# A change to a kernel

A Trainium2 kernel in raw Bass. Each change is traced through the code before it is run; then its result is given, and at the end why.

## The inputs

From the reference program:

~~~python
D_MODEL = 1024
BATCH = 1
SEQ = 256
DEPTH = 4
CHUNK = 64
QBLOCK = 128
ROPE_THETA = 10000.0
EPS = 1e-6
N_MIXERS = 3
N_A = (DEPTH + 2) // 3
N_B = (DEPTH + 1) // 3
N_C = DEPTH // 3
A_WIDTH = D_MODEL
CONV_WIDTH = 3
B_HEADS = 16
B_HEAD_DIM = 64
B_WIDTH = B_HEADS * B_HEAD_DIM
IDX_HEADS = 8
IDX_DIM = 64
IDX_ROPE_DIM = 32
TOPK_MAX = 256
B_IN_COLS = 4 * B_WIDTH + IDX_HEADS * IDX_DIM + IDX_DIM + IDX_HEADS
C_HEADS = 16
C_Q_LORA = 384
C_KV_LORA = 256
C_NOPE = 64
C_ROPE = 32
C_V = 64
C_QK = C_NOPE + C_ROPE
C_WIDTH = C_HEADS * C_V
C_IN_COLS = C_Q_LORA + C_KV_LORA + C_ROPE + C_WIDTH
DEPTH_2 = 2
N_MIXERS_2 = 2
EXPAND = 2
D_INNER = EXPAND * D_MODEL
POOL_WINDOWS = (2, 4, 8, 16)
N_POOL_GROUPS = len(POOL_WINDOWS)
POOL_GROUP_DIM = D_INNER // N_POOL_GROUPS
SB_HEADS = 16
SB_QK_DIM = 64
SB_V_DIM = D_INNER // SB_HEADS
SB_QK_WIDTH = SB_HEADS * SB_QK_DIM
Q_BLOCK = 128
RMS_EPS = 1e-6
N_POOL_LAYERS = (DEPTH_2 + 1) // 2
N_SB_LAYERS = DEPTH_2 // 2
def setup_inputs(seed=0):
    out = dict(first_inputs(seed))
    for name, value in second_inputs(seed + 1).items():
        if name != "x":
            out[name + "_2"] = value
    return out
def setup_inputs(seed=0):
    import zlib
    import numpy as np
    out = dict(_drawn_inputs(seed))
    spreads = {}
    factors = {'b_norm': 2.781,
     'b_q_norm': 8.0,
     'b_k_norm': 8.0,
     'c_norm': 8.0,
     'c_q_lat_norm': 8.0,
     'c_kv_lat_norm': 8.0,
     'c_q_norm': 8.0,
     'c_k_norm': 8.0,
     'norm_g_2': 4.042,
     'pool_scale_2': 7.192,
     'norm_f_2': 2.712}
    for name, (base, spread) in spreads.items():
        noise = np.random.default_rng([zlib.crc32(name.encode()), seed]).standard_normal(out[name].shape)
        drawn = base * np.exp(spread * noise) if base else spread * noise
        out[name] = __import__('jax').numpy.asarray(drawn.astype(out[name].dtype))
    for name, factor in factors.items():
        out[name] = (out[name] * factor).astype(out[name].dtype)
    return out
~~~

## The kernel

This version passes the check below. Parts that the changes do not touch are left out, as marked.

~~~python
from contextlib import ExitStack
import numpy as np
import concourse.bass as bass
from concourse import mybir
F32 = mybir.dt.float32
F32R = mybir.dt.float32r
I32 = mybir.dt.int32
ACT = mybir.ActivationFunctionType
ALU = mybir.AluOpType
ds = bass.ds
P = 128
D = 1024
T = 256
NK = D // P
NT = T // P
# ... lines 16 to 26 left out
A0, B0, C0, A1, P0, S0, END = 0, 10, 22, 36, 46, 62, 78
G_A, G_CW, G_CB, G_B, G_C, G_N2, G_NF = 0, 16, 64, 80, 88, 96, 112
G_QL, G_KVL, G_BQ, G_BK, G_CQ, G_CK, G_PS = 120, 123, 125, 126, 127, 128, 129
# ... lines 30 to 33 left out
def shape_constants():
# ... lines 35 to 38 left out
    for col, block, half, used in ((C_RB, 64, 32, 64), (C_RI, 64, 16, 32)):
# ... lines 40 to 56 left out
    count = np.stack([1.0 / np.minimum(np.arange(T) + 1, w) for w in (2, 4, 8, 16)]).astype(np.float32)
# ... lines 58 to 61 left out
        self.eng, self.sem, self.n, self.reg, self.per = eng, sem, 0, None, 0
# ... lines 63 to 74 left out
def build(nc, a, out):
    ctx = ExitStack()
    with ctx:
# ... lines 78 to 90 left out
        xh, xl = put("xh", [P, NK, T], F32R), put("xl", [P, NK, T], F32R)
# ... lines 92 to 96 left out
        arena = put("arena", [P, 48, T])
# ... lines 98 to 107 left out
        grow = at("grow", [P, 2, P], F32, arena_at + 22 * tile_bytes)
        vB = at("vB", [P, NT, 1024], F32, arena_at + 16 * tile_bytes)
        vC = at("vC", [P, NT, 1024], F32, arena_at + 32 * tile_bytes)
        vS = at("vS", [P, NT, 2048], F32, arena_at + 16 * tile_bytes)
# ... lines 112 to 116 left out
        count = at("count", [P, 4 * T], F32, arena_at + 43 * tile_bytes)
        cst = put("cst", [P, C_COLS])
        ident, ones, tri = (cst[:, c:c + P] for c in (C_ID, C_ONE, C_TRI))
        rotB, rotI = cst[:, C_RB:C_RB + P], cst[:, C_RI:C_RI + P]
# ... lines 121 to 141 left out
        acc = ctx.enter_context(nc.psum_tensor("acc", [P, 4, 512], F32))
        aux = ctx.enter_context(nc.psum_tensor("aux", [P, 4, 512], F32))
        sems = {}
        def sem(name):
            if name not in sems:
                sems[name] = ctx.enter_context(nc.semaphore(name))
            return sems[name]
        landed = [sem("landed0"), sem("landed1")]
# ... lines 150 to 152 left out
        def acc_tile(s, n):
            return acc[:, 2 * s + n // 2, (n % 2) * T:(n % 2) * T + T]
        def logit_buf(h):
# ... lines 156 to 162 stand in the diff
            shapes[u] = (3, 384)
        POOL_UNITS = [("x", 0), ("z", 0), ("x", 1), ("mix", 0), ("z", 1), ("x", 2), ("mix", 1), ("z", 2), ("x", 3),
                      ("mix", 2), ("z", 3), ("mix", 3)]
        for i, (kind, g) in enumerate(POOL_UNITS):
            if kind == "mix":
                shapes[P0 + i] = (4, 512)
        for first in (A0 + 8, B0 + 10, C0 + 12, A1 + 8):
            shapes[first] = shapes[first + 1] = (4, 1024)
        for first in (P0 + 12, S0 + 12):
            for u in range(first, first + 4):
                shapes[u] = (4, 1024)
        def unit_shape(u):
            return shapes.get(u, (8, 512))
# ... lines 176 to 181 stand in the diff
            eng.wait_ge(lo_ready, 2 * u - 2)
        @block.sync
        def _(sp):
            def load(u, pieces):
                if u >= 2:
                    free_slot(sp, u)
                for dst, src in pieces:
                    sp.dma_start(dst, src).then_inc(landed[u % 2], 16)
            def slot(u, k, c):
                return raw[u % 2][:, 0:k * c].rearrange("p (k c) -> p k c", k=k)
            def rows(w, k0, k, c0, c):
                return w.rearrange("(k p) c -> p k c", p=P)[:, k0:k0 + k, c0:c0 + c]
            def plain(u, w, k0, c0):
                k, c = unit_shape(u)
                if k % 4 == 0:
                    cuts = [(i * k // 4, k // 4, 0, c) for i in range(4)]
                else:
                    cuts = [(0, k, i * c // 4, c // 4) for i in range(4)]
                load(u, [(slot(u, k, c)[:, ka:ka + kn, ca:ca + cn], rows(w, k0 + ka, kn, c0 + ca, cn))
                         for ka, kn, ca, cn in cuts])
            def conv_layer(u0, j):
                src = a["a_w_in"][j].rearrange("(k p) (s c) -> s p k c", p=P, s=4)
                def step(b, f, guard):
                    dst = slot(b, 8, 512)
                    if guard is not None:
                        sp.wait_ge(lo_ready, guard)
                    for s in range(4):
# ... lines 209 to 215 stand in the diff
                    for b in range(2):
                        step(b, b, 2 * (u0 + b) - 2)
                with sp.Fori(1, 4) as i:
                    for b in range(2):
                        step(b, i * 2 + b, i * 4 + 2 * (u0 + b) - 2)
                for h in range(2):
                    plain(u0 + 8 + h, a["a_w_out"][j], 4 * h, 0)
            def small_inputs(first):
                rows = ((G_A, "a_norm", 16), (G_CW, "a_conv_w", 48), (G_CB, "a_conv_b", 16), (G_B, "b_norm", 8),
                        (G_C, "c_norm", 8), (G_N2, "norm_g_2", 16), (G_NF, "norm_f_2", 8),
                        (G_QL, "c_q_lat_norm", 3), (G_KVL, "c_kv_lat_norm", 2))
                for col, name, c in rows[:1] if first else rows[1:]:
                    sp.dma_start(grow[col:col + c, 0, :], a[name].rearrange("(n c) -> n c", c=P))\
                        .then_inc(sem("a_norm_in" if first else "grow_in"), 16)
# ... lines 230 to 236 left out
                for dst, src in others:
                    sp.dma_start(dst, src).then_inc(sem("grow_in"), 16)
            sp.dma_start(cst[:, :], a["constants"]).then_inc(sem("cst_in"), 16)
            for t in range(NT):
                sp.dma_start(xrow[:, t, :], a["x"][0, t * P:(t + 1) * P, :]).then_inc(sem("x_in"), 16)
            sp.wait_ge(sem("grow_clear"), 1)
# ... lines 243 to 245 left out
            plain(B0, w, 0, 4096)
            u, dst = B0 + 1, slot(B0 + 1, 8, 136)
            load(u, [(dst[:, :, 0:64], rows(w, 0, 8, 4608, 64)), (dst[:, :, 64:128], rows(w, 0, 8, 4608, 64)),
                     (dst[:, 0:4, 128:136], rows(w, 0, 4, 4672, 8)), (dst[:, 4:8, 128:136], rows(w, 4, 4, 4672, 8))])
            for n in range(8):
                plain(B0 + 2 + n, w, 0, 512 * n)
            for h in range(2):
# ... lines 253 to 260 stand in the diff
            for n in range(4):
                plain(C0 + 8 + n, a["c_w_uq"][0], 0, 384 * n)
# ... lines 263 to 276 stand in the diff
            for t in range(NT):
                sp.wait_ge(sem("row_ready"), 2 * t + 2)
                sp.dma_start(out[0, t * P:(t + 1) * P, :], yrow[:, t, :]).then_inc(sem("stored"), 16)
            sp.wait_ge(sem("stored"), 16 * NT)
        @block.scalar
        def _(act):
            me = Chain(act, sem("act_chain"))
            A = nc.scalar.activation
            def split_half(b, lo, hi):
# ... lines 286 to 291 stand in the diff
                        act.wait_ge(unit_done, u - 1)
                    split_half(u % 2, 0, cut)
                if 1 in part:
                    split_half(u % 2, cut, end)
            def renorm(m, gain):
                if gain is not None:
                    for n in range(NK):
                        act.wait_ge(sem("x_ready"), 4 * m + n // 2 + 1)
                        A(xh[:, n, :], xT[:, n, :], ACT.Copy, scale=G[:, gain + n:gain + n + 1])\
# ... lines 301 to 310 left out
            def y_high(count, dst, src):
                act.wait_ge(sem("y_ready"), count)
                A(dst, src, ACT.Copy).then_inc(sem("yh_ready"), 1)
            y_count = [0]
            def conv_layer(u0, m):
                cgS, zr, sz, yA = (arena[:, n, :] for n in (10, 12, 14, 17))
                def step(b, i, j, u):
                    act.wait_ge(unit_done, u + 1)
                    A(cgS, acc_tile(b, 1), ACT.Copy).then_inc(sem("cg_ready"), 1)
                    act.wait_ge(landed[b], i * 64 + 64 * (u0 // 2 + 2))
                    split_half(b, 0, SLOT // 2)
                    act.wait_ge(sem("zr_ready"), ky + j + 1)
                    A(sz, zr, ACT.Silu).then_inc(sem("sz_ready"), 1)
                    split_half(b, SLOT // 2, SLOT)
                    act.wait_ge(sem("y_ready"), y0 + j + 1)
                    A(yh[:, ds(j, 1), :], yA, ACT.Copy).then_inc(sem("yh_ready"), 1)
# ... lines 327 to 350 left out
            def take_heads(u, rows, squares, t, gain):
# ... lines 352 to 354 left out
                A(arena[rows, t:t + 4, :], src, ACT.Copy, scale=G[rows, gain:gain + 1]).then_inc(sem("qk_raw"), 1)
            def head_root(n, dst):
                act.wait_ge(sem("hms_ready"), n)
                A(dst, mean, ACT.Sqrt).then_inc(sem("hsd_ready"), 1)
# ... lines 359 to 361 left out
            ALL, K4, Q4, K64 = slice(0, P), slice(64, 96), slice(0, 96), slice(0, 64)
# ... lines 363 to 379 left out
            A(ident16[:, :], ident[0:HEADS, 0:HEADS], ACT.Copy).then_inc(sem("sel_ready"), 1)
            def values(v, u, n, s):
                act.wait_ge(unit_done, u + 1)
                for t in range(NT):
                    A(v[:, t, 512 * n:512 * n + 512], acc[:, 2 * s + t, :], ACT.Copy,
                      scale=rT[:, 4 + t:5 + t]).then_inc(sem("v_ready"), 1)
# ... lines 386 to 391 left out
            def silu(t, n, count):
                act.wait_ge(sem("z_raw"), count)
                A(arena[:, t:t + n, :], arena[:, t:t + n, :], ACT.Silu).then_inc(sem("z_ready"), 1)
# ... lines 395 to 425 left out
            def latents(u, n0, count):
                act.wait_ge(unit_done, u + 1)
                for n in range(n0, n0 + count):
                    gain = G_QL + n if n < 3 else G_KVL + n - 3
                    A(yh[:, n, :], acc_tile(u % 2, n - n0), ACT.Copy, scale=G[:, gain:gain + 1])\
                        .then_inc(sem("lath_ready"), 1)
                src = acc[:, 2 * (u % 2):2 * (u % 2) + 2, :].rearrange("p b (n t) -> p (b n) t", n=2)
                A(arena[:, 8 + n0:8 + n0 + count, :], src[:, 0:count, :], ACT.Square).then_inc(sem("lat_sq"), 1)
# ... lines 434 to 443 stand in the diff
            split(C0 + 4)
            silu(44, 4, 4)
            split(C0 + 5)
            act.wait_ge(sem("lr_ready"), 1)
            for n in range(4):
# ... lines 449 to 451 left out
                for t in range(NT):
                    ins = A(vC[:, t, 256 * n:256 * n + 256], aux[:, 0, T * t:T * t + T], ACT.Copy,
                            scale=cf[:, LFAC + 2 + t:LFAC + 3 + t])
                ins.then_inc(sem("v_ready"), 1)
                src = acc[K64, 2 * (n % 2):2 * (n % 2) + 2, :].rearrange("p b (n t) -> p (b n) t", n=2)
# ... lines 457 to 477 left out
            for i, (kind, g) in enumerate(POOL_UNITS):
                if kind == "x":
                    split(P0 + i + 2)
                elif kind == "z":
                    act.wait_ge(sem("z_raw"), 4 + g + 1)
                    A(arena[:, 39:43, :], arena[:, 39:43, :], ACT.Silu).then_inc(sem("z_ready"), 1)
                    split(P0 + i + 2)
                else:
                    y_count[0] += 1
                    dst = (yh if g < 2 else y2h)[:, 4 * (g % 2):4 * (g % 2) + 4, :]
                    y_high(y_count[0], dst, arena[:, 39:43, :])
                    split(P0 + i + 2)
                if (kind, g) in (("z", 0), ("mix", 0), ("mix", 1), ("mix", 2)):
                    n = g + (kind == "mix")
                    act.wait_ge(sem("pooled"), n + 1)
                    A(ph[:, :, :], pad[2][:, :, 16:16 + T], ACT.Copy).then_inc(sem("ph_ready"), 1)
            split(P0 + 14)
            split(P0 + 15)
# ... lines 496 to 503 left out
            silu(32, 4, 9)
            split(S0 + 6)
            values(vS, S0 + 5, 0, 1)
# ... lines 507 to 515 stand in the diff
                    me.link(A(l, z, ACT.Abs))
                    me.link(A(l, l, ACT.Exp, scale=-1.0))
                    A(l, l, ACT.Ln, bias=1.0).then_inc(sem("ln_ready"), 1)
# ... lines 519 to 524 left out
                if i >= 3:
                    h = i - 3
                    y_count[0] += 1
# ... lines 528 to 535 stand in the diff
            renorm(6, None)
            root(6)
            act.wait_ge(sem("rt_ready"), 7)
            for t in range(NT):
                for c in range(2):
                    act.wait_ge(sem("out_psum"), 2 * t + c + 1)
                    A(yrow[:, t, 512 * c:512 * c + 512], acc[:, 2 * t + c, :], ACT.Copy,
                      scale=rT[:, 4 + t:5 + t]).then_inc(sem("row_ready"), 1)
        @block.vector
        def _(dve):
            me = Chain(dve, sem("dve_chain"))
            V = nc.vector
            TT, TS, STT = V.tensor_tensor, V.tensor_scalar, V.scalar_tensor_tensor
            def split_half(b, lo, hi):
                TT(wlo[b][:, lo:hi], raw[b][:, lo:hi], whi[b][:, lo:hi].bitcast(F32), ALU.subtract)\
                    .then_inc(lo_ready, 1)
            def split(u, part=(0, 1)):
                cut, end = half_cut(u)
                if 0 in part:
                    dve.wait_ge(hi_ready, 2 * u + 1)
                    split_half(u % 2, 0, cut)
                if 1 in part:
                    dve.wait_ge(hi_ready, 2 * u + 2)
                    split_half(u % 2, cut, end)
            def renorm(m, gain):
                if m == 0:
                    dve.wait_ge(sem("x_psum"), 1)
                for c in range(5):
                    if c < 4:
                        if m and c < 3:
                            dve.wait_ge(sem("out_bank"), 3 * (m - 1) + c + 1)
                        elif m:
                            dve.wait_ge(unit_done, (A0, B0, C0, A1, P0, S0, END)[m])
                        dst = xT[:, 2 * c:2 * c + 2, :]
                        src = aux[:, c, :].rearrange("p (n t) -> p n t", n=2)
                        if m == 0:
                            V.tensor_copy(dst, src).then_inc(sem("x_ready"), 1)
                        else:
                            TT(dst, src, dst, ALU.add).then_inc(sem("x_ready"), 1)
# ... lines 575 to 584 left out
            def factor(m, square=False, spread=True):
# ... lines 586 to 595 left out
                if square:
                    TT(r2[:, :], r[:, :], r[:, :], ALU.mult).then_inc(sem("r2_ready"), 1)
# ... lines 598 to 600 left out
            def take(u, t, name, scale=None, s=None):
                dve.wait_ge(unit_done, u + 1)
                for c in range(2):
                    src, dst = two(acc[:, 2 * (u % 2 if s is None else s) + c, :]), arena[:, t + 2 * c:t + 2 * c + 2, :]
                    if scale is None:
                        ins = TT(dst, src, rb, ALU.mult)
                    else:
                        ins = STT(dst, src, scale, rb, ALU.mult, ALU.mult)
                ins.then_inc(sem(name), 1)
            dve.wait_ge(sem("ga_psum"), 1)
# ... lines 611 to 618 left out
            def conv_layer(u0, j2, k):
                cgS, u0t, zr, bgr, sz, c1, g, yA = (arena[:, n, :] for n in (10, 11, 12, 13, 14, 15, 16, 17))
                w0 = G_CW + 24 * j2
                def col(n, j):
                    return G[:, ds(j + n, 1)]
                def step(b, j, u):
                    dve.wait_ge(unit_done, u + 1)
                    TT(zr, acc_tile(b, 3), r[:, :], ALU.mult).then_inc(sem("zr_ready"), 1)
                    dve.wait_ge(sem("cg_ready"), j + (8 * k + 1))
                    TT(u0t, cgS, acc_tile(b, 2), ALU.mult).then_inc(sem("u0_ready"), 1)
                    TT(bgr, acc_tile(b, 0), r[:, :], ALU.mult).then_inc(sem("acc_free"), 1)
                    dve.wait_ge(hi_ready, u * 2 + 5)
                    split_half(b, 0, SLOT // 2)
                    dve.wait_ge(sem("u_ready"), j + (8 * k + 1))
                    me.link(TS(c1, upad[:, 2:T + 2], col(w0 + 16, j), col(G_CB + 8 * j2, j), ALU.mult, ALU.add))
                    me.link(STT(c1, upad[:, 1:T + 1], col(w0 + 8, j), c1, ALU.mult, ALU.add))
                    me.link(STT(c1, upad[:, 0:T], col(w0, j), c1, ALU.mult, ALU.add))
                    dve.wait_ge(hi_ready, u * 2 + 6)
                    split_half(b, SLOT // 2, SLOT)
                    dve.wait_ge(sem("gate_ready"), j + (8 * k + 1))
                    TT(yA, c1, g, ALU.mult).then_inc(sem("y_ready"), 1)
# ... lines 640 to 655 left out
            TT(arena[:, 36, :], acc_tile(1, 0), r[:, :], ALU.mult).then_inc(sem("idx_raw"), 1)
# ... lines 657 to 661 left out
            def rope_sin(rows, sin, n):
# ... lines 663 to 667 left out
                TT(sin_part[rot[0] % 2][rows, 0:n, :], src, by, ALU.mult).then_inc(sem("side_used"), 1)
# ... lines 669 to 676 left out
            def head_factor(n, dst, sums, coef, addend, post, const):
# ... lines 678 to 686 left out
                if post is None:
                    newton(dst, mean, scrap).then_inc(sem("hr_ready"), 1)
# ... lines 689 to 697 left out
            def factor_low(n, src):
                dve.wait_ge(sem("fh_ready"), n)
                TT(fl[:, :], src, fh[:, :].bitcast(F32), ALU.subtract).then_inc(sem("fl_ready"), 1)
            ALL = slice(0, P)
            dve.wait_ge(sem("table_ready"), 2)
            sinB, sinI = table[:, 1, :], table[:, 3, :]
            for n in (2, 2, 1):
                rope_sin(ALL, sinI, n)
            split(B0 + 4)
            for h in range(8):
                dve.wait_ge(sem("idx_relu"), h + 1)
                for t, (lo, hi) in enumerate(((0, P), (P, W384))):
# ... lines 710 to 715 left out
                    if t == 0:
                        ins.then_inc(sem("idx_half"), 1)
                    else:
# ... lines 719 to 728 stand in the diff
                me.link(STT(s, mask[:, lo:hi], HIDDEN / NEG, s, ALU.mult, ALU.add))
                for _ in range(TOPK // 8):
                    me.link(V.max(top8[:, :], s))
                    me.link(V.match_replace(s, top8[:, :], s, TAKEN))
# ... lines 733 to 750 stand in the diff
            take(B0 + 8, 24, "z_raw")
            split(B0 + 10)
            for n in range(4):
                spread_norm(ALL, 8 + 2 * n, 8 + n)
            take(B0 + 9, 28, "z_raw")
            def gate(t, z0, bank, n):
# ... lines 757 to 759 left out
                TT(ytmp[:, :], acc[:, bank, 0:T], arena[:, z0 + t, :], ALU.mult).then_inc(sem("y_ready"), 1)
                gate_n[0] += 1
            gate_n = [8]
            def softmax_heads(layer, bias, z0, last_out):
                h0 = HEADS * layer
                for i in range(HEADS + 4):
                    if i < HEADS:
# ... lines 767 to 775 left out
                        TT(st[:, 0:2], st[:, 0:2], by, ALU.mult).then_inc(sem("logits"), 1)
# ... lines 777 to 793 left out
            def latents_low(u, n0, count, done):
                dve.wait_ge(sem("lath_ready"), n0 + count)
                dve.wait_ge(sem("lat_sq"), done)
                for n in range(n0, n0 + count):
                    gain = G_QL + n if n < 3 else G_KVL + n - 3
                    STT(yl[:, n, :], acc_tile(u % 2, n - n0), G[:, gain:gain + 1], yh[:, n, :].bitcast(F32),
                        ALU.mult, ALU.subtract).then_inc(sem("latl_ready"), 1)
            K4, Q4, K64 = slice(64, 96), slice(0, 96), slice(0, 64)
# ... lines 802 to 812 stand in the diff
                me.link(STT(cf[:, LMEAN + n:LMEAN + n + 2], aux[:, 1, 66 + n:68 + n], 1.0 / width,
                            cf[:, LSCR:LSCR + 2], ALU.mult, ALU.mult))
            TS(cf[:, LMEAN:LMEAN + 4], cf[:, LMEAN:LMEAN + 4], EPS, None, ALU.add).then_inc(sem("lms_ready"), 1)
# ... lines 816 to 822 stand in the diff
            me.link(newton(lf, cf[:, LMEAN:LMEAN + 4], cf[:, LSCR:LSCR + 4]))
            for n in (0, 2):
                ins = TT(lf[:, n:n + 2], lf[:, n:n + 2], rT[:, 4:6], ALU.mult)
# ... lines 826 to 832 left out
            take(C0 + 3, 44, "z_raw")
            split(C0 + 5)
            bb = r2[K64, :].rearrange("p (n t) -> p n t", n=1).broadcast_to([64, 2, T])
            for n in range(4):
# ... lines 837 to 840 left out
                ins.then_inc(sem("k_raw"), 1)
# ... lines 842 to 872 left out
            def pool_y_low(g):
                dve.wait_ge(sem("yh_ready"), 32 + g + 1)
                rows = slice(4 * (g % 2), 4 * (g % 2) + 4)
# ... lines 876 to 878 left out
            for i, (kind, g) in enumerate(POOL_UNITS):
                dve.wait_ge(unit_done, P0 + i + 1)
                psum = [two(acc[:, 2 * (i % 2) + c, :]) for c in range(2)]
                if kind == "x":
                    if g:
                        dve.wait_ge(sem("pooled"), g)
                    for c in range(2):
                        ins = TT(pad[0][:, 2 * c:2 * c + 2, mid], psum[c], rb, ALU.mult)
                        ins.then_inc(sem("xb_taken"), 1)
                    split(P0 + i + 2)
                elif kind == "z":
# ... lines 890 to 892 left out
                    for c in range(2):
                        ins = TT(arena[:, 39 + 2 * c:41 + 2 * c, :], psum[c], rb, ALU.mult)
                    ins.then_inc(sem("z_raw"), 1)
                    split(P0 + i + 2)
# ... lines 897 to 903 stand in the diff
                    gate_n[0] += 1
                    split(P0 + i + 2)
            pool_y_low(3)
            split(P0 + 14)
            split(P0 + 15)
# ... lines 909 to 912 left out
            take(S0, 0, "sb_raw", 0.125)
            split(S0 + 2)
            take(S0 + 1, 8, "sb_raw")
            split(S0 + 3)
            take(S0 + 2, 4, "sb_raw", 0.125)
            split(S0 + 4)
            take(S0 + 3, 12, "sb_raw")
            split(S0 + 5)
            take(S0 + 4, 32, "z_raw")
            split(S0 + 6)
            dve.wait_ge(sem("stick_in"), 16)
            for i in range(HEADS + 3):
# ... lines 925 to 929 left out
                if i < HEADS:
                    dve.wait_ge(sem("z_psum"), i + 1)
                    if i >= 2:
# ... lines 933 to 941 stand in the diff
                    TT(work[:, h % 2, :], work[:, h % 2, :], aux[:, 2 + h % 2, 0:W384], ALU.subtract)\
                        .then_inc(sem("expo_ready"), 1)
                if i >= 3:
# ... lines 945 to 948 left out
                    TT(ytmp[:, :], acc[:, h % 2, 0:T], arena[:, 32 + h, :], ALU.mult).then_inc(sem("y_ready"), 1)
# ... lines 950 to 961 left out
        def _(pool):
            TT, TS = nc.gpsimd.tensor_tensor, nc.gpsimd.tensor_scalar
            me = Chain(pool, sem("pool_chain"))
            nc.gpsimd.memset(grow[:, :, :], 1.0).then_inc(sem("grow_clear"), 1)
# ... lines 966 to 970 left out
            def y_low(dst, src, high):
                yl_n[0] += 1
                pool.wait_ge(sem("yh_ready"), yl_n[0])
                TT(dst, src, high.bitcast(F32), ALU.subtract).then_inc(sem("yl_ready"), 1)
            def conv_layer(k):
                cgS, u0t, zr, bgr, sz, c1, g, yA = (arena[:, n, :] for n in (10, 11, 12, 13, 14, 15, 16, 17))
                if k == 1:
                    pool.wait_ge(sem("x_ready"), 13)
                    pool.dma_start(count[:, :], a["counts"].broadcast_to([P, 4 * T])).then_inc(sem("count_in"), 16)
# ... lines 980 to 982 left out
                with pool.Fori(0, 8) as j:
                    pool.wait_ge(sem("u0_ready"), j + (8 * k + 1))
                    TT(upad[:, 2:T + 2], u0t, r2[:, :], ALU.mult).then_inc(sem("u_ready"), 1)
                    pool.wait_ge(sem("acc_free"), j + (8 * k + 1))
                    pool.wait_ge(sem("sz_ready"), j + (8 * k + 1))
                    TT(g, bgr, sz, ALU.mult).then_inc(sem("gate_ready"), 1)
# ... lines 989 to 1011 left out
            def token_squares(m):
# ... lines 1013 to 1015 left out
                TT(arena[:, 0, :], arena[:, 0, :], arena[:, 1, :], ALU.add).then_inc(sem("sq_sum"), 1)
# ... lines 1017 to 1022 left out
            def rope(tiles, cos, rows, use):
# ... lines 1024 to 1028 left out
                TT(tiles, tiles, sin_part[n % 2][rows, 0:tiles.shape[1], :], ALU.add).then_inc(sem("rope_done"), 1)
                rope_n[0] += 1
            ALL, K4, Q4 = slice(0, P), slice(64, 96), slice(0, 96)
# ... lines 1032 to 1042 left out
            rope(arena[K4, 39:40, :], table[:, 2, :], K4, 15)
            pool.wait_ge(sem("rope_done"), 12)
            nc.gpsimd.tensor_copy(arena[K4, 16:32, :], arena[K4, 39:40, :].broadcast_to([32, 16, T]))\
                .then_inc(sem("kr_spread"), 1)
            for n in range(8):
                rope(arena[K4, 2 * n:2 * n + 2, :], table[:, 2, :], K4, 16 + n + (4 if n >= 6 else 0))
# ... lines 1049 to 1054 left out
            ins.then_inc(sem("pad_clear"), 1)
            mid = slice(16, 16 + T)
            pool.wait_ge(sem("pad_clear"), 1)
# ... lines 1058 to 1070 stand in the diff
                pool.wait_ge(sem("ph_ready"), g + 1)
                TT(pl[:, :, :], pad[2][:, :, mid], ph[:, :, :].bitcast(F32), ALU.subtract).then_inc(sem("pl_ready"), 1)
                pool.wait_ge(sem("pl_ready"), g + 1)
# ... lines 1074 to 1081 left out
        def _(pe):
            def mm(out_, lhsT, rhs, start, stop=False):
                return nc.tensor.matmul(out_, lhsT, rhs, start=start, stop=stop, skip_group_check=True)
            def three(out_, wh, wl, h, l, start):
                mm(out_, wh, h, start)
# ... lines 1087 to 1091 left out
            def unit(u, tiles, h, l, before=None, k0=0, first=True, part=None):
                K, C = unit_shape(u)
                wh, wl = w_view(u, K, C)
                ka, kn = part or (0, K)
                for k in range(ka, ka + kn):
                    if k == 0:
                        pe.wait_ge(lo_ready, 2 * u + 1)
                    if k == (K + 1) // 2:
                        pe.wait_ge(lo_ready, 2 * u + 2)
                    if before:
                        before(k)
                    for n, (o, c, m) in enumerate(tiles):
                        ins = three(o, wh[:, k, c:c + m], wl[:, k, c:c + m], h[:, k0 + k, :], l[:, k0 + k, :],
                                    first and k == 0 and n % 2 == 0)
                if ka + kn == K:
                    ins.then_inc(unit_done, 1)
            def in_tiles(s):
                return [(acc_tile(s, n), P * n, P) for n in range(4)]
# ... lines 1110 to 1126 left out
            def spread_late(m):
                def before(k):
                    if k == 4:
                        spread(m)
                return before
            def spread(m):
                pe.wait_ge(sem("rt_ready"), m + 1)
                for t in range(NT):
                    ins = mm(aux[:, 1, t * P:t * P + P], rT[:, 4 + t:5 + t].broadcast_to([P, P]), ident, True)
                ins.then_inc(sem("r_psum"), 1)
            def out_unit(u, k0, h, l, wait, first):
                unit(u, [(aux_tile(n), P * n, P) for n in range(NK)], h, l, wait, k0=k0, first=first)
            def last_out_unit(u, k0, h, l, before):
# ... lines 1140 to 1142 left out
                for n in range(NK):
                    c = slice(P * n, P * n + P)
                    for k in range(4):
                        ins = three(aux_tile(n), wh[:, k, c], wl[:, k, c], h[:, k0 + k, :], l[:, k0 + k, :], False)
                    if n % 2 and n < NK - 1:
# ... lines 1148 to 1160 stand in the diff
                nc.tensor.transpose(aux[:, 2, 0:P], grow[:, 0, :], ident)
                nc.tensor.transpose(aux[:, 2, P:P + 18], grow[0:18, 1, :], ident[0:18, 0:18]).then_inc(sem("g_psum"), 1)
            def out_pair(u, y0):
                out_unit(u, 0, yh, yl, lambda kt: pe.wait_ge(sem("yl_ready"), y0 + kt + 1), True)
                last_out_unit(u + 1, 4, yh, yl, lambda: pe.wait_ge(sem("yl_ready"), y0 + 8))
            def conv_layer(u0, m, k, y0):
                unit(u0, in_tiles(0), xh, xl, x_wait(m))
                square_sums(m)
                unit(u0 + 1, in_tiles(1), xh, xl, spread_late(m))
# ... lines 1170 to 1183 left out
            unit(B0, in_tiles(0), xh, xl, x_wait(1))
# ... lines 1185 to 1204 left out
            def rotate(tiles, rot, rows, out_rows):
                o = side_bank()
                mm(o[0:out_rows, 0:T * tiles.shape[1]], rot[rows, 0:out_rows], tiles, True)\
                    .then_inc(sem("side_psum"), 1)
# ... lines 1209 to 1226 left out
            ALL, K4, Q4, K64 = slice(0, P), slice(64, 96), slice(0, 96), slice(0, 64)
            pair_ones = cst[:, C_SEL2 + 14:C_SEL2 + 16]
            def taken(name, count):
                pe.wait_ge(sem(name), count)
# ... lines 1231 to 1237 left out
            for h in range(8):
# ... lines 1239 to 1241 left out
                t, rows = 32 + h // 2, slice(64 * (h % 2), 64 * (h % 2) + 64)
                o = aux[:, h % 2, :]
                mm(o[:, 0:P], arena[rows, t, 0:P], arena[rows, 36, 0:P], True)
                mm(o[:, P:W384], arena[rows, t, P:T], arena[rows, 36, :], True).then_inc(sem("idx_s"), 1)
# ... lines 1246 to 1255 left out
            token_sums(aux[:, 0, 0:32], sqy[:, 0:8, :], ALL, pair_ones, True).then_inc(sem("ssq_heads"), 1)
# ... lines 1257 to 1274 left out
            token_sums(aux[:, 0, 32:64], sqy[:, 8:16, :], ALL, pair_ones, True).then_inc(sem("ssq_heads"), 1)
# ... lines 1276 to 1284 left out
            def softmax_heads(layer, q, k, v):
                h0 = HEADS * layer
                for i in range(HEADS + 3):
                    if i < HEADS:
# ... lines 1289 to 1292 left out
                        mm(o[:, P:W384], qh[:, P:T], kh, True).then_inc(sem("s_psum"), 1)
# ... lines 1294 to 1302 left out
                    if i >= 3:
                        h = i - 3
                        t, rows = h // 2, slice(64 * (h % 2), 64 * (h % 2) + 64)
# ... lines 1306 to 1308 left out
                        o, PT = acc[rows, t % 2, :], work[:, 2 + h % 2, :]
                        mm(o[:, 0:T], v[:, 0, 64 * h:64 * h + 64], PT[:, 0:T], True)
                        mm(o[:, P:T], v[:, 1, 64 * h:64 * h + 64], PT[:, T:W384], False).then_inc(sem("pv_done"), 1)
# ... lines 1312 to 1315 left out
            pe.wait_ge(sem("side_used"), 15)
            taken("z_raw", 1)
            softmax_heads(0, pair(0), pair(8), vB)
# ... lines 1319 to 1338 stand in the diff
                         ident, True)
            ins.then_inc(sem("b_psum"), 1)
            def ukv(n):
                u = C0 + 4 + n
                wh, wl = w_view(u, 2, 512)
                for k in range(2):
                    pe.wait_ge(lo_ready, 2 * u + 1 + k)
                    for i in range(4):
                        c = slice(P * i, P * i + 64)
                        three(acc_tile(n % 2, i)[K64], wh[:, k, c], wl[:, k, c], yh[:, 3 + k, :], yl[:, 3 + k, :],
                              k == 0 and i % 2 == 0)
                if n:
                    taken("v_ready", 4 + n)
                for k in range(2):
                    vh, vl = (w[:, k, :].rearrange("p (h c) -> p h c", h=4)[:, :, 64:128] for w in (wh, wl))
                    for t in range(NT):
# ... lines 1355 to 1358 left out
            def k_sums(n):
                taken("k_sq", n + 1)
                return token_sums(aux[:, 1, 32 + 4 * n:64], sqx[:, 4 * n:4 * n + 4, :], K64, ones[K64, 0:1], n == 0)
            def q_heads(n):
                ins = token_sums(aux[:, 1, 4 * n:32], sqx[:, 4 * n:4 * n + 4, :], Q4, ones[Q4, 0:1], n == 0)
                if n == 3:
                    ins.then_inc(sem("ssq_heads"), 1)
                for i in range(2):
# ... lines 1367 to 1373 stand in the diff
                if n >= 1:
                    k_sums(n - 1)
            for n in range(4):
                taken(*(("k_raw", 3 + n) if n < 2 else ("qk_raw", 4 + n - 1)))
                u, s = C0 + 8 + n, n % 2
                unit(u, [(acc_tile(s, i)[0:96], 96 * i, 96) for i in range(4)], yh, yl)
# ... lines 1380 to 1383 left out
                if n:
                    taken("qk_raw", 4 + n)
# ... lines 1386 to 1399 left out
            for i, (kind, g) in enumerate(POOL_UNITS):
# ... lines 1401 to 1406 left out
                unit(P0 + i, in_tiles(i % 2), *((ph, pl) if kind == "mix" else (xh, xl)),
                     x_wait(4) if i == 0 else spread_late(4) if i == 1 else None)
# ... lines 1409 to 1414 left out
            last_out_unit(P0 + 15, 4, y2h, y2l, lambda: pe.wait_ge(sem("yl_ready"), 36))
            unit(S0, in_tiles(0), xh, xl, x_wait(5))
# ... lines 1417 to 1427 left out
            for i in range(HEADS + 2):
                if i < HEADS:
# ... lines 1430 to 1432 left out
                    mm(o[:, 0:T], kh[:, 0:P], qh, True)
                    mm(o[:, T:W384], kh[:, P:T], qh[:, P:T], True).then_inc(sem("z_psum"), 1)
                if 1 <= i <= HEADS:
# ... lines 1436 to 1439 left out
                    o, sp = aux[:, 2 + h % 2, :], work[:, 2 + h % 2, :]
                    mm(o[:, 0:T], tri, sp[:, 0:T], True)
                    mm(o[:, P:T], ones, sp[:, T:W384], False)
                    mm(o[:, T:W384], tri, sp[:, T:W384], False).then_inc(sem("c_psum"), 1)
# ... lines 1444 to 1456 stand in the diff
                if i >= 2:
                    h = i - 2
                    pe.wait_ge(sem("a_ready"), h + 1)
                    pe.wait_ge(sem("v_ready"), 8 + 2 * (h // 4 + 1))
                    if h >= 2:
                        pe.wait_ge(sem("y_ready"), 36 + h - 1)
                    else:
                        taken("z_raw", 9)
                    o, w = acc[:, h % 2, :], work[:, 4 + h % 2, :]
                    mm(o[:, 0:T], vS[:, 0, P * h:P * h + P], w[:, 0:T], True)
                    mm(o[:, P:T], vS[:, 1, P * h:P * h + P], w[:, T:W384], False).then_inc(sem("sb_pv"), 1)
# ... lines 1468 to 1502 left out
~~~

## The check

Each version is built for the chip and then run in the instruction-level simulator with its race detector on. The run must end, and the outputs must be finite and agree with the reference within bounds. A version can fail by a data race, a semaphore race, a deadlock, NaN or inf, wrong values, a read of memory that it has not written, or a refusal by the build. The simulator fills memory that was never written with NaN and refuses most reads of bytes that still belong to an earlier tile. The race detector takes semaphore waits and drains, with what follows from them, as order. Queue order serves between TensorE's matmuls and transposes, except in the row-tile case below; on another engine it does not order a compute instruction's write after an earlier compute instruction's read, whatever the distance. It also counts as data races, when nothing orders them, two engines on one PSUM bank and 32-partition quadrant, reads included; two matmuls from different row tiles of one tiling mode into one bank and quadrant; and two Pool instructions in which different Q7 cores both read or both write the same 16 partitions, the cores being counted from each operand's start partition. A wait on an engine's compute instruction covers its earlier compute instructions. Most reads of SBUF or PSUM bytes last written under another tensor's name are refused, padding included.

## Change 1, to the kernel above

~~~diff
--- before.py
+++ after.py
@@ -156,7 +156,7 @@
             return work[:, (0, 1, 4)[h % 3], :], stat[:, h % 3, :]
         def aux_tile(n):
             return aux[:, n // 2, (n % 2) * T:(n % 2) * T + T]
-        shapes = {B0 + 1: (8, 136), C0 + 1: (8, 160)}
+        shapes = {B0 + 1: (8, 136), C0 + 2: (8, 160)}
         for u in range(C0 + 4, C0 + 8):
             shapes[u] = (2, 512)
         for u in range(C0 + 8, C0 + 12):
@@ -176,6 +176,7 @@
         def half_cut(u):
             k, c = unit_shape(u)
             return (k + 1) // 2 * c, k * c
+        FILLERS = (("v", 1), ("z", 1), ("z", 2), ("v", 2), ("z", 3), ("v", 3))
         FILL = [(f, 4 * half, 4) for f in range(6) for half in range(2)]
         FILLED = (2, 4, 6, 8, 10, 12)
         def free_slot(eng, u):
@@ -209,7 +210,10 @@
                         sp.dma_start(dst[:, :, s * P:s * P + P], src[s][:, :, ds(f * P, P)])\
                             .then_inc(landed[b], 16)
                 if u0 == 0:
-                    step(0, 0, None)
+                    dst = slot(0, 8, 512)
+                    for k, signal in ((0, sem("first_half")), (4, landed[0])):
+                        for s in range(4):
+                            sp.dma_start(dst[:, k:k + 4, s * P:s * P + P], src[s][:, k:k + 4, 0:P]).then_inc(signal, 16)
                     small_inputs(False)
                     step(1, 1, None)
                 else:
@@ -253,8 +257,8 @@
                 plain(B0 + 10 + h, a["b_w_out"][0], 4 * h, 0)
             w = a["c_w_in"][0]
             plain(C0, w, 0, 0)
-            plain(C0 + 1, w, 0, 512)
-            plain(C0 + 2, w, 0, 672)
+            plain(C0 + 1, w, 0, 672)
+            plain(C0 + 2, w, 0, 512)
             plain(C0 + 3, w, 0, 1184)
             for n in range(4):
                 plain(C0 + 4 + n, a["c_w_ukv"][0], 0, 512 * n)
@@ -263,14 +267,14 @@
             for h in range(2):
                 plain(C0 + 12 + h, a["c_w_out"][0], 4 * h, 0)
             conv_layer(A1, 1)
-            for i, (kind, g) in enumerate(POOL_UNITS):
+            for i, (kind, j) in enumerate(POOL_UNITS):
                 if kind == "mix":
-                    plain(P0 + i, a["pool_w_2"][0, g], 0, 0)
+                    plain(P0 + i, a["pool_w_2"][0, 3 - j], 0, 0)
                 else:
-                    plain(P0 + i, a["pool_w_in_2"][0], 0, 512 * g + (2048 if kind == "z" else 0))
+                    plain(P0 + i, a["pool_w_in_2"][0], 0, 512 * (3 - j) + (2048 if kind == "z" else 0))
             for h in range(4):
-                plain(P0 + 12 + h, a["pool_w_out_2"][0], 4 * h, 0)
-            for n, c in enumerate((0, 2, 1, 3, 8, 4, 5, 9, 6, 10, 7, 11)):
+                plain(P0 + 12 + h, a["pool_w_out_2"][0], 4 * (3 - h), 0)
+            for n, c in enumerate((0, 2, 1, 3, 8, 4, 5, 9, 10, 6, 11, 7)):
                 plain(S0 + n, a["sb_w_in_2"][0], 0, 512 * c)
             for h in range(4):
                 plain(S0 + 12 + h, a["sb_w_out_2"][0], 4 * h, 0)
@@ -286,6 +290,12 @@
                 A(whi[b][:, lo:hi], raw[b][:, lo:hi], ACT.Copy).then_inc(hi_ready, 1)
             def split(u, part=(0, 1)):
                 cut, end = half_cut(u)
+                if u == 0:
+                    act.wait_ge(sem("first_half"), 64)
+                    split_half(0, 0, cut)
+                    act.wait_ge(landed[0], 64)
+                    split_half(0, cut, end)
+                    return
                 if 0 in part:
                     act.wait_ge(landed[u % 2], 64 * (u // 2 + 1))
                     if u >= 2:
@@ -434,10 +444,10 @@
             latents(C0, 0, 4)
             root(2)
             split(C0 + 2)
-            latents(C0 + 1, 4, 1)
+            split(C0 + 3)
+            latents(C0 + 2, 4, 1)
             act.wait_ge(sem("kr_ready"), 1)
             A(arena[K4, 13, :], arena[K4, 38, :], ACT.Square).then_inc(sem("lat_sq"), 1)
-            split(C0 + 3)
             act.wait_ge(sem("lms_ready"), 1)
             A(cf[:, LFAC:LFAC + 4], cf[:, LMEAN:LMEAN + 4], ACT.Sqrt).then_inc(sem("lsd_ready"), 1)
             silu(40, 4, 3)
@@ -507,9 +517,9 @@
             nc.scalar.preload_act_table_set("natural_log_exp_and_others")
             for i in range(HEADS + 3):
                 if i in FILLED:
-                    f = FILLED.index(i)
-                    if f % 2 == 0:
-                        values(vS, S0 + 6 + f, f // 2 + 1, 1)
+                    kind, n = FILLERS[FILLED.index(i)]
+                    if kind == "v":
+                        values(vS, S0 + 6 + FILLED.index(i), n, 1)
                 if i < HEADS:
                     z, l = work[:, i % 2, :], work[:, 2 + i % 2, :]
                     act.wait_ge(sem("zs_ready"), i + 1)
@@ -528,8 +538,9 @@
                     y_high(y_count[0], (yh if h < 8 else ySh)[:, h % 8, :], ytmp[:, :])
                 if i < 14:
                     split(S0 + 7 + i // 2, (i % 2,))
-                if i in (5, 9, 13):
-                    silu(32 + i - 1, 4, 9 + (i - 1) // 4)
+                if i - 1 in FILLED and FILLERS[FILLED.index(i - 1)][0] == "z":
+                    n = FILLERS[FILLED.index(i - 1)][1]
+                    silu(32 + 4 * n, 4, 9 + n)
                     nc.scalar.preload_act_table_set("natural_log_exp_and_others")
             split(S0 + 14)
             split(S0 + 15)
@@ -719,10 +730,10 @@
                         ins.then_inc(sem("idx_used"), 1)
                 dve.wait_ge(sem("idx_half"), h + 1)
                 dve.wait_ge(sem("idx_used"), h + 1)
+            split(B0 + 5)
             dve.wait_ge(sem("table_ready"), 4)
             rope_sin(ALL, sinB, 2)
             rope_sin(ALL, sinB, 2)
-            split(B0 + 5)
             STT(cf[:, RR:RR + 2], rT[:, 4:6], 1 / 64, rT[:, 4:6], ALU.mult, ALU.mult).then_inc(sem("rr_ready"), 1)
             def top64(lo, hi):
                 s = score[:, lo:hi]
@@ -733,18 +744,18 @@
                 TS(pick[:, lo:hi], s, (HIDDEN + TAKEN) / 2, NEG, ALU.is_gt, ALU.mult).then_inc(sem("picked"), 1)
             dve.wait_ge(sem("mask_in"), 16)
             top64(0, P)
+            split(B0 + 6)
             rope_sin(ALL, sinB, 2)
             rope_sin(ALL, sinB, 2)
-            split(B0 + 6)
             dve.wait_ge(sem("rr_ready"), 1)
             head_factor(1, fq, aux[:, 0, 0:32], cf[:, RR:RR + 2], EPS, rT[:, 4:6], 64 ** -0.5)
+            split(B0 + 7)
             rope_sin(ALL, sinB, 2)
             rope_sin(ALL, sinB, 2)
-            split(B0 + 7)
             top64(P, W384)
+            split(B0 + 8)
             rope_sin(ALL, sinB, 2)
             rope_sin(ALL, sinB, 2)
-            split(B0 + 8)
             head_factor(2, fk, aux[:, 0, 32:64], cf[:, RR:RR + 2], EPS, rT[:, 4:6], 1.0)
             split(B0 + 9)
             factor_low(1, aux[0:HEADS, 0, T:2 * T])
@@ -802,11 +813,12 @@
             latents_low(C0, 0, 4, 1)
             factor(2)
             split(C0 + 2)
-            latents_low(C0 + 1, 4, 1, 2)
-            TT(arena[K4, 38, :], acc_tile(1, 1)[K4], r[K4, :], ALU.mult).then_inc(sem("kr_ready"), 1)
+            take(C0 + 1, 40, "z_raw")
+            split(C0 + 3)
+            latents_low(C0 + 2, 4, 1, 2)
+            TT(arena[K4, 38, :], acc_tile(0, 1)[K4], r[K4, :], ALU.mult).then_inc(sem("kr_ready"), 1)
             dve.wait_ge(sem("kr_ready"), 1)
             TS(arena[K4, 39, :], arena[K4, 38, :], G[K4, G_CK:G_CK + 1], None, ALU.mult).then_inc(sem("krg"), 1)
-            split(C0 + 3)
             me.link(TT(cf[:, LSCR:LSCR + 2], rT[:, 4:6], rT[:, 4:6], ALU.mult))
             dve.wait_ge(sem("lat_psum"), 1)
             for n, width in ((0, 384), (2, 256)):
@@ -816,7 +828,6 @@
             me.link(TS(cf[:, KR96:KR96 + 2], aux[:, 1, 64:66], 1 / 96, EPS, ALU.mult, ALU.add))
             dve.wait_ge(sem("lms_ready"), 1)
             rope_sin(K4, sinI, 1)
-            take(C0 + 2, 40, "z_raw")
             dve.wait_ge(sem("lsd_ready"), 1)
             lf = cf[:, LFAC:LFAC + 4]
             me.link(V.reciprocal(lf, lf))
@@ -897,7 +908,7 @@
                 else:
                     dve.wait_ge(sem("z_ready"), 4 + g + 1)
                     for n in range(4):
-                        c = G_PS + 4 * g + n
+                        c = G_PS + 4 * (3 - g) + n
                         ins = STT(arena[:, 39 + n, :], acc_tile(i % 2, n), G[:, c:c + 1], arena[:, 39 + n, :],
                                   ALU.mult, ALU.mult)
                     ins.then_inc(sem("y_ready"), 1)
@@ -933,9 +944,9 @@
                         dve.wait_ge(sem("a_ready"), i - 1)
                     TT(work[:, i % 2, :], aux[:, i % 2, 0:W384], mask[:, :], ALU.add).then_inc(sem("zs_ready"), 1)
                 if i in FILLED:
-                    f = FILLED.index(i)
-                    if f % 2:
-                        take(S0 + 6 + f, 32 + 4 * (f // 2 + 1), "z_raw", s=1)
+                    kind, n = FILLERS[FILLED.index(i)]
+                    if kind == "z":
+                        take(S0 + 6 + FILLED.index(i), 32 + 4 * n, "z_raw", s=1)
                 if 1 <= i <= HEADS:
                     h = i - 1
                     dve.wait_ge(sem("c_psum"), h + 1)
@@ -1058,13 +1069,13 @@
             for g in range(4):
                 pool.wait_ge(sem("xb_taken"), 2 * g + 2)
                 src = 0
-                for n in range(g + 1):
+                for n in range(4 - g):
                     w, lo = 2 ** n, 2 ** (n + 1) - 1
                     dst = 1 + n % 2
                     me.link(TT(pad[dst][:, :, lo:16 + T], pad[src][:, :, lo:16 + T],
                                pad[src][:, :, lo - w:16 + T - w], ALU.add))
                     src = dst
-                inv = count[:, T * g:T * g + T].rearrange("p (n t) -> p n t", n=1).broadcast_to([P, 4, T])
+                inv = count[:, T * (3 - g):T * (4 - g)].rearrange("p (n t) -> p n t", n=1).broadcast_to([P, 4, T])
                 pool.wait_ge(sem("count_in"), 16)
                 me.link(TT(pad[src][:, :, mid], pad[src][:, :, mid], inv, ALU.mult))
                 TT(pad[2][:, :, mid], pad[src][:, :, mid], pad[0][:, :, mid], ALU.subtract).then_inc(sem("pooled"), 1)
@@ -1148,13 +1159,13 @@
                         ins.then_inc(sem("out_bank"), 1)
                 ins.then_inc(unit_done, 1)
             pe.wait_ge(sem("cst_in"), 16)
-            pe.wait_ge(sem("a_norm_in"), 16)
-            nc.tensor.transpose(acc[:, 3, 0:16], grow[0:16, 0, :], ident[0:16, 0:16]).then_inc(sem("ga_psum"), 1)
             pe.wait_ge(sem("x_in"), 32)
             for n in range(NK):
                 for t in range(NT):
                     ins = nc.tensor.transpose(aux_tile(n)[:, t * P:t * P + P], xrow[:, t, n * P:n * P + P], ident)
             ins.then_inc(sem("x_psum"), 1)
+            pe.wait_ge(sem("a_norm_in"), 16)
+            nc.tensor.transpose(acc[:, 3, 0:16], grow[0:16, 0, :], ident[0:16, 0:16]).then_inc(sem("ga_psum"), 1)
             def transpose_parameters():
                 pe.wait_ge(sem("grow_in"), 16 * 16)
                 pe.wait_ge(sem("x_ready"), 3)
@@ -1319,20 +1330,23 @@
             out_pair(B0 + 10, 8)
             unit(C0, in_tiles(0), xh, xl, x_wait(2))
             square_sums(2)
-            unit(C0 + 1, [(acc_tile(1, 0), 0, P), (acc_tile(1, 1)[0:96], 64, 96)], xh, xl)
-            spread(2)
+            unit(C0 + 1, in_tiles(1), xh, xl, spread_late(2))
             taken("latl_ready", 4)
-            unit(C0 + 2, in_tiles(0), xh, xl)
-            taken("lat_sq", 3)
-            for col, tiles, rows in ((64, (13,), K4), (66, (8, 9, 10), ALL), (68, (11, 12), ALL)):
-                for t in range(NT):
-                    for n in tiles:
-                        ins = mm(aux[:, 1, col + t:col + t + 1], arena[rows, n, t * P:t * P + P], ones[rows, 0:1],
-                                 col == 64 and t == 0)
-            ins.then_inc(sem("lat_psum"), 1)
-            taken("krg", 1)
-            rotate(arena[K4, 39:40, :], rotI, K4, 96)
-            unit(C0 + 3, in_tiles(1), xh, xl)
+            unit(C0 + 2, [(acc_tile(0, 0), 0, P), (acc_tile(0, 1)[0:96], 64, 96)], xh, xl)
+            def latent_sums(k):
+                if k != 4:
+                    return
+                taken("lat_sq", 3)
+                for col, tiles, rows in ((64, (13,), K4), (66, (8, 9, 10), ALL), (68, (11, 12), ALL)):
+                    for t in range(NT):
+                        for n in tiles:
+                            ins = mm(aux[:, 1, col + t:col + t + 1], arena[rows, n, t * P:t * P + P], ones[rows, 0:1],
+                                     col == 64 and t == 0)
+                ins.then_inc(sem("lat_psum"), 1)
+                taken("krg", 1)
+                rotate(arena[K4, 39:40, :], rotI, K4, 96)
+            taken("z_raw", 3)
+            unit(C0 + 3, in_tiles(1), xh, xl, latent_sums)
             taken("lr_ready", 1)
             for t in range(NT):
                 ins = mm(aux[:, 1, T + t * P:T + t * P + P], cf[:, LFAC + 2 + t:LFAC + 3 + t].broadcast_to([P, P]),
@@ -1367,7 +1381,7 @@
                     rotate(arena[K4, 4 * n + 2 * i:4 * n + 2 * i + 2, :], rotI, K4, 96)
             taken("latl_ready", 5)
             for n in range(4):
-                taken(*(("z_raw", 3 + n) if n < 2 else ("k_raw", n - 1)))
+                taken(*(("kr_ready", 1) if n == 0 else ("z_raw", 4) if n == 1 else ("k_raw", n - 1)))
                 ukv(n)
                 if n == 1:
                     taken("z_raw", 4)
@@ -1444,13 +1458,9 @@
                 if i < len(FILL):
                     f, k0, kn = FILL[i]
                     if k0 == 0:
-                        if f == 0:
-                            taken("v_ready", 10)
-                        elif f % 2 == 0:
-                            taken("z_raw", 9 + f // 2)
-                        else:
-                            taken("v_ready", 10 + 2 * (f // 2 + 1))
-                    if f % 2 == 0:
+                        kind, n = FILLERS[f - 1] if f else ("v", 0)
+                        taken(*(("v_ready", 10 + 2 * n) if kind == "v" else ("z_raw", 9 + n)))
+                    if FILLERS[f][0] == "v":
                         v_unit(S0 + 6 + f, 1, k0, kn)
                     else:
                         unit(S0 + 6 + f, in_tiles(1), xh, xl, part=(k0, kn))
~~~

### Trace

1. The hunks in order.
- `shapes`: the (8,160) unit moves from C0+1 (23) to C0+2 (24).
- `FILLERS`: new order v1, z1, z2, v2, z3, v3.
- SP, unit 0: eight DMAs, four on the new `first_half`, four on `landed[0]`.
- SP, C: columns 672 and 512 swap between units 23 and 24.
- SP, pool and S: groups load as 3-j; S columns become 5, 9, 10, 6, 11, 7.
- ACT `split(0)`: two waits.
- ACT, C: `split(C0+3)` goes ahead of `latents(C0+2,4,1)`.
- ACT, S: `values` and `silu` follow `FILLERS`.
- DVE, B: `split(B0+5..8)` go ahead of the `rope_sin` pairs.
- DVE, C: `take(C0+1,40)` moves early; the latent is read from acc slot 0.
- DVE: `G_PS` index 3-g; `take` follows `FILLERS`.
- Pool: `range(4-g)` window steps, `count` slice 3-g.
- PE: the `acc[:, 3, 0:16]` transpose goes after the x transposes.
- PE, C: units reordered, `latent_sums` hook, new `taken` waits.
- PE, S: filler waits.

2. Unit 0. Rows k 0..3 cover `raw[0]` columns 0..2047 and give `first_half` 4×16 = 64. Rows 4..7 give `landed[0]` 64, so the later totals 64·(u//2+1) are unchanged. `half_cut(0)` = (2048, 4096) matches the halves. The Trainium skill, "DMA: Bandwidth & Descriptors", says only the full count means landed; both waits ask for the full 64. Unit 2 cannot add to `landed[0]` early, since its guard is `lo_ready` ≥ 2·2−2 = 2.

3. PE start. `x_psum` and `ga_psum` each still have one increment. DVE waits `ga_psum` and then `x_psum` in `renorm(0)`; neither transpose waits on DVE. No cycle forms.

4. B splits. Does DVE's `split(B0+5)` need a rotation that waits on the `rope_sin` now behind it? It needs `hi_ready` from ACT, which needs `unit_done` ≥ 14 (unit B0+3 finished). The PE and ACT order in lines 363–391 and 1231–1284 is left out, so this is not settled by printed lines.

5. C layer, acc slots. Unit 22 writes slot 0, read by ACT `latents` and DVE `latents_low`, which waits `lat_sq` 1. Unit 24 reuses slot 0 after `taken("latl_ready", 4)`, which covers both readers. Unit 23 writes slot 1, read by `take(C0+1,40)`, the third `z_raw` increment. Unit 25 reuses slot 1 after `taken("z_raw", 3)`. `ukv(0)` writes slot 0 after `latl_ready` 5 and `kr_ready` 1, the last DVE read of `acc_tile(0,1)`. `ukv(1)` waits `z_raw` 4. On bank 0, ACT reads end at `lat_sq` 2, which DVE awaits before its reads. All slot reuses are covered.

6. C layer, cycles. ACT `split(25)` needs `unit_done` ≥ 24 (unit 23) and `landed[1]`, freed by `lo_ready` 48 from `split(23)`. DVE runs `take(23)`, `split(25)`, then `latents_low(24)`, which needs unit 24; that unit needs only `lo_ready` 50 from the earlier `split(24)`. `latent_sums` at k=4 needs `lat_sq` 3 and `krg` 1, neither of which depends on unit 25. `take` uses `rb` after `factor(2)`, whose spread is issued at k=4 of unit 23. Can arena 40..43 still be read from layer B when written earlier? `take(C0+1)` waits `unit_done` ≥ 24, so it follows the B output units; readers in omitted lines are not visible.

7. aux bank 1. `latent_sums` writes columns 64..69 with `start` on the first matmul. DVE's read of the spread in `factor(2)` precedes `kr_ready`, which precedes `lat_sq` 3. Ordered. Unit 25 accumulates in acc banks 2–3, so the inserted `start` flags clear none of its bits.

8. S fillers. f=0..5 carry columns 5, 9, 10, 6, 11, 7, that is v1, z1, z2, v2, z3, v3, agreeing with `FILLERS`. PE's waits before f=0..5 are `v_ready` 10, `v_ready` 12, `z_raw` 10, `z_raw` 11, `v_ready` 14, `z_raw` 12, each the reader of the previous filler. `values` runs at ACT trips 2, 8, 12; head 4 needs `v_ready` 12, head 8 (PE trip 10) needs 14, head 12 (trip 14) needs 16. v2 finishes at PE trip 7 and is copied at ACT trip 8. `silu` runs at trips 5, 7, 11 on `z_raw` 10, 11, 12, taken at DVE trips 4, 6, 10. Heads 4, 8, 12 are gated at DVE trips 7, 11, 15. `silu(40,…)` at ACT trip 7 needs DVE trip 6, which needs unit 70, finished at PE trip 5. Counts rise in order with no cycle.

9. Pool windows, by hand. `pad[0]` holds x; the loop sets `dst = 1 + n % 2`.
- g=0: n=0..3, dst 1, 2, 1, 2; src ends 2, window 16, `count` slice 3.
- g=1: dst 1, 2, 1; src 1, window 8, slice 2.
- g=2: dst 1, 2; src 2, window 4, slice 1.
- g=3: dst 1; window 2, slice 0.
Window, count, weights 3-j, `G_PS` 3-g and output rows 4·(3-h) all name the same group. For n=3, lo=15, w=8, the read starts at column 7, which n=2 wrote (lo=7). For n=2 the read starts at 3, written by n=1. For n=1 the read starts at 1, written by n=0. Every column read has a writer.

10. Pool hazards on `pad`. ACT's `ph` copy and Pool's `pl` read `pad[2]`; Pool waits `ph_ready` and `pl_ready` g+1 before the next group writes it. Within a group each step is `me.link`ed. With src=2 the final subtract is in place after a linked multiply. When src=1 (g=1, 3) the final `TT` reads `pad[1]`; the next group's n=0 write follows the `ph_ready` wait, which follows `pooled`. DVE rewrites `pad[0]` after `pooled` g, and `pl` does not read it. Closed.

11. Cross-group padding. g=0 leaves columns below 16 of `pad[1]` and `pad[2]` as sums of the cleared zeros of `pad[0]`, hence zeros. Later groups read correct values. Lines 1049–1054 and 1074–1081 are left out.

12. Weighing. No printed line gives an unordered access, a cycle or a mismatched index. The riskiest new access is `ukv(0)` overwriting acc slot 0 while the latent and rope key are read, closed by `taken("latl_ready", 5)` with `("kr_ready", 1)`. The open risks are a deadlock from the earlier B splits and an unordered write to arena 40..43, both resting on omitted lines. The version is expected to pass.

Verdict before the run: it passes the check (chance of passing: 62 in 100).

### Result

The version passed the check.

## Why change 1 passed

A near version deadlocked:

~~~text
DeadlockException: Deadlock detected!
simulate(): machine quiescent with 44 timeline(s) still parked — deadlock:
  core 0 I-2460: parked on SemWait { wait: SyncWait { sync_type: semaphore, id: 102, ant_name: Some("hi_ready"), wait_mode: sem_ge_imm, wait_value: Some(51), wait_reg: None }, receive_overhead_ns: 7 }
  core 0 I-294: parked on SemWait { wait: SyncWait { sync_type: semaphore, id: 103, ant_name: Some("lo_ready"), wait_mode: sem_ge_imm, wait_value: Some(52), wait_reg: None }, receive_overhead_ns: 0 }
[cut]
~~~

From that version to this one:

~~~diff
--- before.py
+++ after.py
@@ -445,8 +445,8 @@
             root(2)
             split(C0 + 2)
+            split(C0 + 3)
             latents(C0 + 2, 4, 1)
             act.wait_ge(sem("kr_ready"), 1)
             A(arena[K4, 13, :], arena[K4, 38, :], ACT.Square).then_inc(sem("lat_sq"), 1)
-            split(C0 + 3)
             act.wait_ge(sem("lms_ready"), 1)
             A(cf[:, LFAC:LFAC + 4], cf[:, LMEAN:LMEAN + 4], ACT.Sqrt).then_inc(sem("lsd_ready"), 1)
~~~

The reordered C layer could most easily break on the relative order of `split(C0 + 3)` in the ScalarE and VectorE streams. With C0 = 22 this is unit 25. VectorE now runs `take(C0 + 1, 40, "z_raw")`, then `split(C0 + 3)`, and only afterwards the `TT` that increments `kr_ready`. Its `split` waits `hi_ready` ≥ 2·25+1 = 51, which only ScalarE's `split(C0 + 3)` supplies.

In the near version that ScalarE call stood behind `act.wait_ge(sem("kr_ready"), 1)`, so ScalarE waited for VectorE and VectorE for ScalarE. The message agrees: I-2460 is parked on `hi_ready` 51. I-294, parked on `lo_ready` 52, is likely the SP load of unit 27, as `free_slot` waits 2·27−2 = 52; it is a consequence. ScalarE's wait is not in the printed part of the message.

This version puts ScalarE's `split(C0 + 3)` ahead of `latents(C0 + 2, 4, 1)`. There it waits only for `landed[1]` and `unit_done` ≥ 24, neither of which depends on `kr_ready`. The kernel before the change had the call behind the wait safely, because VectorE incremented `kr_ready` before its own split.

The rule comes from the code: a wait blocks its engine's stream, so it must not precede an increment that its own producer needs. The chip is not run.

The trace in hindsight. Step 6 decided it: ScalarE's `split(25)` needs only `unit_done` ≥ 24 and `landed[1]`. It did not name the `kr_ready` wait that this call must precede, and step 12 ranked `ukv(0)` as the riskiest place rather than this cycle.

Step 6 is false in "that unit needs only `lo_ready` 50": unit 24 also follows `taken("latl_ready", 4)`, which is met earlier.

Step 4 and the arena 40..43 question in step 6 rested on left-out lines, as did step 7 (the read in `factor(2)`), step 10 (the `me.link` helper) and step 11. The pass settles, for the simulator's check, that the earlier B splits did not deadlock and that no race was reported on arena 40..43.

To carry over. When a call in a two-engine handshake such as `split` moves earlier on the consuming engine, list every wait that stands before the matching call on the producing engine, and check that none is incremented by the consumer after its moved call.
